# Two sequence-mixing layers, each followed by a sixteen-expert mixture-of-experts layer

A Trainium2 kernel in Tile, and a series of changes to it. Each change is traced through the code, then its result is given.

The kernel keeps 256 tokens of width 1024 in `h` and runs `even()`, `moe(0, False)`, `odd()` and `moe(1, True)` over it. In each `moe`, `gather` multiplies the tokens, split into a high part `xh` and a low part `xl`, by the selection matrix `Pm`, giving seven groups of 128 expert slots in `xg`; `up`, `act`, `turn` and `down` apply the experts, and `scatter` adds the result back into `h` through `PT`. TensorE writes PSUM tiles of the tags `acc` (3 slots), `mm` (2), `tp` (2) and `o` (1), and ScalarE and VectorE evacuate them. Most expert weights stream through ten `slab` buffers, and a conditional `overflow` handles experts with too many tokens. Tile derives every semaphore from the tile accesses, and a tile waits for its slot at its first write.

## The inputs

The reference program's inputs, by name, type and shape:

~~~text
x: float32 [1, 256, 1024]
ev_norm_mix: float32 [1, 1024]
ev_w_in: float32 [1, 1024, 2560]
ev_w_out: float32 [1, 1024, 1024]
s5_lam_re: float32 [1, 16, 64]
s5_lam_im: float32 [1, 16, 64]
s5_log_dt: float32 [1, 16]
s5_b_re: float32 [1, 16, 64, 16]
s5_b_im: float32 [1, 16, 64, 16]
s5_c_re: float32 [1, 16, 16, 64]
s5_c_im: float32 [1, 16, 16, 64]
s5_d: float32 [1, 256]
s5_w_glu: float32 [1, 256, 256]
conv_w: float32 [1, 3, 768]
conv_b: float32 [1, 768]
od_norm_mix: float32 [1, 1024]
od_w_in: float32 [1, 1024, 2340]
od_w_out: float32 [1, 1024, 1024]
moba_q_norm: float32 [1, 64]
moba_k_norm: float32 [1, 64]
nsa_q_norm: float32 [1, 64]
nsa_kcmp_norm: float32 [1, 64]
nsa_ksel_norm: float32 [1, 64]
nsa_kwin_norm: float32 [1, 64]
cmp_pe_k: float32 [1, 32, 64]
cmp_w1_k: float32 [1, 2048, 256]
cmp_w2_k: float32 [1, 256, 64]
cmp_pe_v: float32 [1, 32, 64]
cmp_w1_v: float32 [1, 2048, 256]
cmp_w2_v: float32 [1, 256, 64]
moe_norm: float32 [2, 1024]
moe_w_group: float32 [2, 1024, 4]
moe_b_group: float32 [2, 4]
moe_w_expert: float32 [2, 1024, 16]
moe_b_expert: float32 [2, 16]
moe_w_gate: float32 [2, 16, 1024, 256]
moe_w_up: float32 [2, 16, 1024, 256]
moe_w_down: float32 [2, 16, 256, 1024]
~~~

## The kernel

This version passes the check below. Parts that the changes do not touch are left out, as marked.

~~~python
import math
from contextlib import ExitStack
import concourse.bass as bass
import concourse.tile as tile
from concourse import mybir
from concourse._compat import with_exitstack
F32 = mybir.dt.float32
F32R = mybir.dt.float32r
BF = mybir.dt.bfloat16
I32 = mybir.dt.int32
AF = mybir.ActivationFunctionType
OP = mybir.AluOpType
AX = mybir.AxisListType
EPS = 1e-6
RND = 12582912.0
LOG2E = 1.4426950408889634
LN2H, LN2L = 0.693359375, -2.12194440e-4
EXPC = (1 / 720, 1 / 120, 1 / 24, 1 / 6, 0.5, 1.0, 1.0)
NEG = -1e30
P = 128
_CST = {}
_SML = {}
_S5 = {}
def _table(d, items):
    o = 0
    for n, w in items:
        d[n] = (o, w)
        o += w
    return o
NCST = _table(_CST, [("tri", 128), ("iota", 64), ("cmask", 128), ("m01", 32), ("blk", 128), ("rep", 192), ("bm", 6),
                     ("least", 16), ("sel", 20)])
NSM0 = 8 * 3 + 12 + 32 + 128
NSML = _table(_SML, [("ldt", 8), ("lr", 8), ("li", 8), ("trig", 12), ("gcol", 32), ("ident", 128),
# ... lines 34 to 36 left out
EV_SPLIT = 'vvvvvvvvvvvvvvvvvvvv'
EV_STEPS = '0000000001111111111221111000'
EV_CONV = 'vvvvvv'
OD_SPLIT = 'vvvvvvvvvvvvvvppvvpppvvppppppppppppp'
OD_ORDER = 'T0 S3 C1 M3 E2 Q V-1 D'
EV_OUT_POOL = ()
OD_OUT_POOL = (1, 3, 5, 9, 11, 13)
OD_WAIT = {1: 3, 3: 3, 4: 2, 5: 3, 6: 1, 7: 3}
FIX = 6
OD_SLABS = [(0, 512), (512, 292), (804, 512), (1316, 512), (1828, 512)]
@with_exitstack
def tile_trunk(ctx: ExitStack, tc: tile.TileContext, x, cst, sml, s5c, ev_w_in, ev_w_out, od_w_in, od_w_out,
# ... lines 49 to 51 left out
    cpool = ctx.enter_context(tc.tile_pool(name="consts", bufs=1))
    ring = ctx.enter_context(tc.tile_pool(name="ring", bufs=10))
    big = ctx.enter_context(tc.tile_pool(name="big", bufs=1))
    psum = ctx.enter_context(tc.tile_pool(name="psum", bufs=2, space=bass.MemoryType.PSUM))
    def ps(tag, shape, dt=F32):
        return psum.tile(shape, dt, name=tag, tag=tag, bufs={"acc": 3, "mm": 2, "tp": 2, "o": 1}[tag])
    ctx.enter_context(tc.manual_schedule())
    h = big.tile([P, 2, 1024], F32, name="h")
    S = cpool.tile([P, NSML], F32, name="sml")
    C = cpool.tile([P, NCST], F32, name="cst")
    sy.dma_start(S[:, :NSM0], sml[:, :NSM0])
    def load_x(f):
        v = slice(f * 512, (f + 1) * 512)
        sy.dma_start(h[:, :, v], x[:, v].rearrange("(t p) n -> p t n", p=P))
    load_x(0)
    def cs(n):
        o, w = _CST[n]
        return C[:, o:o + w]
    def sm(n):
        o, w = _SML[n]
        return S[:, o:o + w]
    ident = sm("ident")
    zero = cpool.tile([P, P], BF, name="zero")
    ve.memset(zero, 0.0)
    spare = cpool.tile([P, 1], F32, name="spare")
    ve.memset(spare, 1.0)
    gcol = sm("gcol").rearrange("p (i c) -> p i c", i=4)
    def slab():
        return ring.tile([P, 2048], F32, name="slab")
# ... lines 81 to 92 left out
    def load_od(i):
# ... lines 94 to 100 left out
        return out
    def load_out(src):
        out = []
        for k in range(4):
            s = slab().rearrange("p (c n) -> p c n", c=2)
            sy.dma_start(s, src[k * 2 * P:(k + 1) * 2 * P, :].rearrange("(c p) n -> p c n", p=P))
            out += [s[:, 0], s[:, 1]]
        return out
    def expert(w, l, e):
        return w[l, e] if isinstance(e, int) else w[l, bass.ds(e, 1)].rearrange("o a b -> (o a) b")
    def load_expert(l, e, s=None):
        return [load_half(l, e, m, slab() if s is None else s[m]) for m in range(2)]
    def load_half(l, e, m, s):
        v = s.rearrange("p (k c n) -> p k c n", k=2, c=4)
        for k, w in enumerate((w_gate, w_up)):
            sy.dma_start(v[:, k], expert(w, l, e).rearrange("(p c) f -> p c f", c=8)[:, 4 * m:4 * m + 4])
        return v
# ... lines 118 to 124 left out
    MAGIC = float(0x5F3759DF)
    half = [slice(0, 64), slice(64, 128)]
    def rsq2(pool, y, v, shape, eng=None):
        e = eng or ve
        t = [pool.tile(list(shape), F32, name=f"rsq{i}_{len(shape)}_{shape[-1]}", bufs=2) for i in range(2)]
        e.tensor_scalar(y.bitcast(I32), v.bitcast(I32), -0.5, MAGIC, op0=OP.mult, op1=OP.add)
        e.tensor_scalar(t[0], v, -0.5, None, op0=OP.mult)
        for _ in range(3):
            e.tensor_tensor(t[1], y, y, op=OP.mult)
            e.tensor_tensor(t[1], t[1], t[0], op=OP.mult)
            if eng:
                e.tensor_scalar(t[1], t[1], 1.5, None, op0=OP.add)
                e.tensor_tensor(y, t[1], y, op=OP.mult)
            else:
                e.scalar_tensor_tensor(y, t[1], 1.5, y, op0=OP.add, op1=OP.mult)
    def sumsq(ss, t):
        junk = big.tile([P, 1024], BF, name="junk")
        ac.activation(junk, h[:, t], AF.Square, accum_out=ss[:, t:t + 1])
    def rstd(ss, eng=None):
        rs = big.tile([P, 2], F32, name="rs", bufs=2)
        (eng or ve).tensor_scalar(ss, ss, 1.0 / 1024, EPS, op0=OP.mult, op1=OP.add)
        rsq2(big, rs, ss, (P, 2), eng)
        return rs
    def root_rstd(ss, rs):
        e = [big.tile([P, 2], F32, name=f"rt{i}", bufs=2) for i in range(2)]
        ve.scalar_tensor_tensor(ss[:, 0], ss[:, 1], 1.0 / 1024, ss[:, 0], op0=OP.mult, op1=OP.add)
        ac.activation(e[0], ss[:, 0], AF.Sqrt)
        yield
        ve.reciprocal(rs, e[0])
        ve.tensor_tensor(e[1], rs, rs, op=OP.mult)
        ve.scalar_tensor_tensor(e[1], e[1], -0.5, ss[:, 0], op0=OP.mult, op1=OP.mult)
        ve.scalar_tensor_tensor(rs, e[1], 1.5, rs, op0=OP.add, op1=OP.mult)
    def new_ss():
        return big.tile([P, 2], F32, name="ss", bufs=2)
    def split(hi, lo, src, eng=None):
        ac.activation(hi, src, AF.Copy)
        (eng or ve).tensor_tensor(lo, src, hi.bitcast(F32), op=OP.subtract)
    def copy(i, o, s):
        if i % 2:
            ac.activation(o, s, AF.Copy)
        else:
            ve.tensor_copy(o, s)
    def col(v, c):
        return v[:, c * P:(c + 1) * P]
    def h_T(i):
        xh = big.tile([P, 8, 256], F32R, name="xh")
        xl = big.tile([P, 8, 256], F32R, name="xl")
# ... lines 172 to 188 left out
    def warm(n):
        p = ps("tp", [P, 512])
        for _ in range(n):
            pe.matmul(p.rearrange("p (a n) -> p a n", a=4), zero, zero[:, None, :].to_broadcast([P, 4, P]), start=True,
                      stop=True)
    def late_consts():
        nonlocal identb, trib, cmaskb, onesb, wr
        identb = cpool.tile([P, P], BF, name="identb")
        po.tensor_copy(identb, ident)
        trib = cpool.tile([P, P], BF, name="trib")
        po.tensor_copy(trib, cs("tri"))
        cmaskb = cpool.tile([P, P], BF, name="cmaskb")
        po.tensor_copy(cmaskb, cs("cmask"))
        onesb = cpool.tile([P, P], BF, name="onesb")
# ... lines 203 to 209 left out
    def even():
        with tc.tile_pool(name="even", bufs=1, reuse_waits="tile") as sp:
            order = [("u", 0), ("u", 1)] + [(k, j) for j in range(6) for k in ("xc", "gc", "gb")]
            W, slabs = {}, {}
            def weights(i):
                if i < 20:
                    wh = sp.tile([P, 8, P], F32R, name="w", bufs=6)
                    wl = sp.tile([P, 8, P], F32R, name="w", bufs=6)
                    W[i] = [wh, wl]
                    if i:
                        parts(i, 0, 8)
            def parts(i, a, b):
                wh, wl = W[i][:2]
                split(wh[:, a:b], wl[:, a:b], slabs[i // 4][i % 4][:, a:b], po if EV_SPLIT[i] == 'p' else ve)
# ... lines 224 to 237 left out
            xh, xl, more = h_T(0)
            def mm(i, c0, c1):
                if c0 == 0:
                    W[i].append(ps("mm" if i > 1 else "acc", [P, 256]))
# ... lines 242 to 260 left out
            rB = sp.tile([P, 2, 256], F32, name="rB")
            yh = big.tile([P, 8, 256], F32R, name="yh")
            yl = big.tile([P, 8, 256], F32R, name="yl")
            uT = sp.tile([P, 2, 256], F32, name="uT")
            z = sp.tile([P, 258], F32, name="z")
# ... lines 266 to 271 left out
            for i, (k, j) in enumerate(order):
# ... lines 273 to 288 left out
                elif k == "xc":
                    st["xc"] = sp.tile([P, 256], F32, name="xc")
                    tt(st["xc"], p, rB[:, 1], op=OP.mult)
                elif k == "gc":
                    tt(z[:, 2:], p, st["xc"], op=OP.mult)
                    cv = sp.tile([P, 256], F32, name="cv")
# ... lines 295 to 300 left out
                else:
                    y = sp.tile([P, 256], F32, name="yb", tag="xc")
                    tt(y, p, st["cv"], op=OP.mult)
                    split(yh[:, 2 + j], yl[:, 2 + j], y)
                if i == 17:
                    dense = Dense(lambda: sp.tile([P, 1024], F32R, name="w", bufs=6), 1024,
# ... lines 307 to 315 left out
    class Dense:
        def __init__(s, alloc, n, units, yh, yl, pool):
            s.alloc, s.n, s.units, s.yh, s.yl, s.pool, s.W, s.done = alloc, n, units, yh, yl, pool, {}, 0
        def weights(s, k):
# ... lines 320 to 350 left out
        def add(s, t, f, acc):
# ... lines 352 to 356 left out
            if not t and o:
                x_in["xh"] = big.tile([P, 2, 8, P], F32R, name="xhm", tag="xh")
                first_part(0)
    class S5:
        def __init__(s, sp):
            s.sp = sp
        def first(s):
            sp = s.sp
            s.T = T = lambda n, shape=(P, 8), dt=F32: sp.tile(list(shape), dt, name=n)
# ... lines 366 to 412 left out
        def load(s):
            s.cw = s.sp.tile([P, NS5], F32, name="s5c")
            sy.dma_start(s.cw, s5c)
            s.glu = s.cw[:, _S5["glu"][0]:][:, :_S5["glu"][1]]
        def prep(s):
            T = s.T
# ... lines 419 to 426 left out
            W = T("s5W", (P, 4, 8))
# ... lines 428 to 473 left out
            def cmul(o, a, b):
                tt(y1, a, b2(b[:, 0]), op=OP.mult)
                tt(y2, a, b2(b[:, 1]), op=OP.mult)
                tt(o[:, 0], y1[:, 0], y2[:, 1], op=OP.subtract)
                tt(o[:, 1], y1[:, 1], y2[:, 0], op=OP.add)
# ... lines 479 to 487 left out
            w12 = s.sp.tile([P, 2, 4, 8, 16], F32, name="s5w", tag="s5X")
# ... lines 489 to 501 left out
            E = T("s5E", (P, 2, 8, 64))
# ... lines 503 to 531 left out
            s.Oc = Oc = s.sp.tile([P, 4, 2, 8, 16], F32, name="s5Oc", tag="s5Bc")
# ... lines 533 to 536 left out
        def shuffle(s, uT):
            sp = s.sp
            s.uT = uT
            uS = sp.tile([P, 2, 4, 64], F32, name="uS")
            ve.tensor_copy(uS, uT.rearrange("p i (c s) -> p i s c", s=4))
            s.u4 = u4 = sp.tile([P, 9, 64], F32, name="u4")
# ... lines 543 to 546 left out
        def spread(s, v, i):
            Z = s.Z[i % 2]
            for q in range(2):
                sl, o = slice(64 * q, 64 * q + 64), slice(16 * q, 16 * q + 16)
                copy(1, Z[sl, :, :, o].rearrange("p r a h -> p (r a) h"), v[sl].rearrange("p r a h -> p (r a) h"))
            return Z
        def steps(s, yh, yl):
# ... lines 554 to 556 left out
            def rows(r):
                for q in range(2):
                    sl, o = slice(64 * q, 64 * q + 64), slice(16 * q, 16 * q + 16)
                    copy(q, s.Bk[sl, :, :, o], s.Bc[sl, :, r].rearrange("p k a h -> p a k h"))
# ... lines 561 to 581 left out
            D = sp.tile([P, 2, 8, 64], F32, name="s5D", tag="s5Bk")
            t12 = sp.tile([P, 2, 2, 8, 64], F32, name="s5t", tag="s5ET")
# ... lines 584 to 587 left out
            Z = [s.spread(s.Bc[:, l], l) for l in range(2)]
            yield
            pk = [ps("tp", [P, 4, P]) for _ in range(2)]
            def lag(l):
                for i in range(2):
                    f = lambda v: v[:, 4 * i:4 * i + 4].rearrange("p a h -> p (a h)")
                    pe.matmul(pk[i][:, l], f(Z[l][:, 0]), f(Cb[:, 0]), start=True, stop=False)
                    pe.matmul(pk[i][:, l], f(Z[l][:, 1]), f(Cb[:, 1]), start=False, stop=True)
# ... lines 596 to 619 left out
            X = T("s5X", (P, 2, 8, 65))
# ... lines 621 to 628 left out
            Z = [s.spread(s.Oc[:, t], t) for t in range(2)]
# ... lines 630 to 649 left out
            yT = sp.tile([P, 2, 256], F32, name="s5yT", tag="uS")
# ... lines 651 to 654 left out
            for m in range(2):
# ... lines 656 to 658 left out
                sg = sp.tile([P, 256], F32, name="s5g", tag=f"s5Z{m}")
# ... lines 660 to 663 left out
    def odd():
        with tc.tile_pool(name="odd", bufs=1, reuse_waits="tile") as sp:
            T = lambda n, shape, dt=F32, bufs=1, tag=None: sp.tile(list(shape), dt, name=n, bufs=bufs, tag=tag or n)
# ... lines 667 to 678 left out
            def work():
                for j in list(jobs):
                    if next(j, jobs) is jobs:
                        jobs.remove(j)
# ... lines 683 to 697 left out
            def quantum():
# ... lines 699 to 719 left out
                work()
            def quanta(n):
                for _ in range(n):
                    quantum()
            fl = big.tile([P, 2, 16, 64], F32, name="fl", tag="yh")
# ... lines 725 to 749 left out
            def keys(i):
# ... lines 751 to 753 left out
                N = []
# ... lines 755 to 803 left out
            def plain_values(i):
                o = vm if i == 8 else vsw.rearrange("p t b n -> p t (b n)")
                for t in range(2):
                    ac.activation(o[:, t], acc[i][t][:, 0:256], AF.Copy, scale=rs[:, t:t + 1])
                if i == 2:
                    for t in range(2):
                        ac.activation(gates[:, t].rearrange("p b k g -> p (b k g)"), acc[2][t][:, 256:292], AF.Sigmoid,
                                      scale=rs[:, t:t + 1])
                yield
            E = big.tile([P, 2048], F32, name="early", tag="yl")
# ... lines 814 to 818 left out
            w2 = sm("w2").rearrange("p (i c n) -> p i c n", i=2, c=2)
            po.tensor_copy(w2c, w2.rearrange("p i c n -> p c i n"))
            kcS, vpad = T("kcS", (P, 224), F32R), T("vpad", (96, 2, 6, 64))
            po.memset(kcS.bitcast(F32), 0.0)
            def blocks(i):
                for t in range(2):
                    ac.activation(kd[:, t], heads(acc[i][t])[:, :, None, :].to_broadcast([P, 4, 2, 64]), AF.Copy,
                                  scale=rs[:, t:t + 1])
                yield
                for i in range(2):
                    p = ps("tp", [P, 2, 2, P])
                    for hd in range(2):
                        for t in range(2):
                            pe.transpose(p[:, hd, t], kd[:, t, 2 * i + hd].rearrange("p a d -> p (a d)"), ident)
                    for r in range(2):
                        v = p[half[r]]
                        iv = bass.AP(tensor=v.tensor, offset=v.offset + r, ap=[v.ap[0], [2, 16], [256, 2], [16, 15]])
                        o = fl[half[r], i].rearrange("p s (h n) -> p s h n", h=2)[:, :, :, 0:15]
                        tt(o, iv, pev[half[r], i, :, None, None].to_broadcast([64, 16, 2, 15]), op=OP.add)
                    yield
            def compressed(ph):
                ac.activation(hid, ph, AF.Gelu_apprx_tanh)
                yield
                p = ps("tp", [P, 2, P])
                for c in range(2):
                    pe.transpose(p[:, c], hid[:, c * P:(c + 1) * P], ident)
                ve.tensor_copy(hT, p)
                yield
                p = ps("tp", [P, P])
                for c in range(2):
                    pe.matmul(p, hT[:, c], w2c[:, c].rearrange("p i n -> p (i n)"), start=(c == 0), stop=(c == 1))
                ac.activation(kc, p, AF.Copy)
                css, crs, sq = T("css", (P, 1)), T("crs", (P, 1)), T("csq", (P, 64), tag="hn", bufs=3)
                ac.activation(sq, p[:, 0:64], AF.Square, accum_out=css)
                po.tensor_scalar(css, css, 1.0 / 64, EPS, op0=OP.mult, op1=OP.add)
                rsq2(sp, crs, css, (P, 1), po)
                for _ in range(2):
                    yield
                ts(kn, kc[0:64, None, 0:64].to_broadcast([64, 2, 64]), crs[0:64], None, op0=OP.mult)
                yield
                p = ps("tp", [P, 512])
                pe.transpose(p[:, 0:64], kn.rearrange("p c d -> p (c d)"), ident[0:64, 0:64])
                rep = cs("rep").rearrange("p (h m) -> p h m", h=2)
                for hd in range(2):
                    pe.matmul(p[0:96, 128 + 128 * hd:256 + 128 * hd], rep[:, hd], kc, start=True, stop=True,
                              skip_group_check=True)
                v = p[:, 0:64].rearrange("p (h n) -> p h n", h=2)[:, :, 0:16]
                o = kcS[:, 0:64].rearrange("p (h m n) -> p h m n", h=2, m=2)
                ac.activation(o[:, :, 0], v, AF.Copy, scale=gkc)
                stt(o[:, :, 1], v, gkc, o[:, :, 0].bitcast(F32), op0=OP.mult, op1=OP.subtract)
                for hd in range(2):
                    tt(vpad[:, hd], p[0:96, None, 192 + 128 * hd:256 + 128 * hd].to_broadcast([96, 6, 64]),
                       cs("bm")[0:96, :, None].to_broadcast([96, 6, 64]), op=OP.mult)
                yield
                yield from batch(3)
# ... lines 874 to 877 left out
            def batch(i):
                g0 = 2 * (i - 3)
                sc = T("sc", (P, 2, 2, 6, 16))
                po.memset(sc, 0.0)
                s = T("sb", (P, 2, 2, 2, 16))
                bcg = lambda m: m[:, :, None, :].to_broadcast([P, 2, 2, 16])
                for k in range(2):
                    p = ps("acc", [P, 512])
# ... lines 886 to 922 left out
            U = [{} for _ in units]
            ready = set()
            O = {}
# ... lines 926 to 948 left out
            def maxima(u):
                parts, w, nk = shape(u)
                mx = U[u]["m"] = T("mx", (P, 4), bufs=3)[:, :len(parts)]
                tr(mx[:, :, None], U[u]["s"].rearrange("p (q n) -> p q n", n=w)[:, :, :nk], axis=AX.X, op=OP.max,
                   negate=True)
# ... lines 954 to 984 left out
            def values(u):
# ... lines 986 to 994 left out
                for v in us:
                    for q, (k, b) in enumerate(shape(v)[0]):
                        for c in range(t + 1):
                            ops.append((b, c, k, U[v]["pT"][:, q * nk + c * P:q * nk + (c + 1) * P]))
                first, n = [t == 0] * 2, len(ops)
                for b, c, k, r in sorted(ops, key=lambda x: x[:3]):
                    v = vsw[:, c, b, 64 * k:64 * k + 64] if g < 6 else vm[:, c, (2 * (g - 6) + k) * 64:][:, :64]
                    pe.matmul(o[half[k], t * P:(t + 1) * P], v, r, start=first[k], stop=(g > 5), skip_group_check=True,
                              tile_position=(0, 64 * k))
                    first[k] = False
                if t == 1:
                    if g < 6:
                        for k in range(2):
                            pe.matmul(o[half[k]], vpad[:, k, g], pcT[g][:, k], start=False, stop=True,
                                      skip_group_check=True, tile_position=(0, 64 * k))
                    c = (2 + g) % 8
                    split(yh[:, c], yl[:, c], o)
                    ready.add(g)
            after.update({0: blocks(0), 1: keys(1), 7: keys(7), 2: plain_values(2), 8: plain_values(8)})
            after.update({i: queries(i) for i in (3, 4, 5, 6)})
            quanta(9)
            ph = ps("o", [P, 256])
            for j in range(16):
                for i in range(2):
                    pe.matmul(ph[half[i]], fl[:, i, j], w1[i][j // 8][:, j % 8], start=(j == 0), stop=(j == 15),
                              tile_position=(0, 64 * i))
                if j % 4 == 3:
                    work()
            jobs.append(compressed(ph))
            quanta(4)
            yh = big.tile([P, 8, 256], F32R, name="yh")
            yl = big.tile([P, 8, 256], F32R, name="yl")
            dense, nd = None, 0
            for i in range(-3, nu + 1):
                for c in OD_ORDER.split():
                    if c == 'Q':
                        quanta(3 if i == -3 else 1)
                    elif c == 'D':
                        if dense and nd < 8 and nd in ready:
                            dense.weights(nd + 3)
                            for t in range(2):
                                dense.mm(nd, t, low, nd == 0, nd == 7)
                            nd += 1
                    else:
                        j = i + int(c[1:])
                        if 0 <= j < nu:
                            dict(S=scores, C=scaled, M=maxima, E=exps, T=turned, V=values)[c[0]](j)
                if nq == 36 and not dense and not jobs:
                    wo = load_out(od_w_out)
                    dense = Dense(lambda: wtile()[:, :512], 512,
                                  [((2 + i) % 8, wo[i], o) for o in (0, 512) for i in range(8)], yh, yl,
                                  OD_OUT_POOL)
                    dense.weights(2)
# ... lines 1048 to 1060 left out
    def turn_h(t, c0, n, tag, eng):
        q = ps(tag, [P, 4, P])[:, :n]
        for c in range(n):
            pe.transpose(q[:, c], col(h[:, t], c0 + c), ident)
        copy(eng, x_in["xT"][:, c0:c0 + n, t * P:(t + 1) * P], q)
    def half_sum(t, f):
        if t + f == 0:
            x_in["ss"] = big.tile([P, 2, 2], F32, name="ssm")
        junk = big.tile([P, 1024], BF, name="junk")
        ac.activation(junk[:, :512], h[:, t, f * 512:(f + 1) * 512], AF.Square, accum_out=x_in["ss"][:, f, t:t + 1])
    def first_part(t):
        ac.activation(x_in["xh"][:, t], h[:, t].rearrange("k (c p) -> k c p", c=8), AF.Copy)
    def router_in():
        x_in["xT"] = big.tile([P, 8, 256], F32, name="xT", tag="xl")
        turn_h(0, 0, 4, "mm", 0)
    def moe(l, out_of):
        with tc.tile_pool(name=f"moe{l}", bufs=1, reuse_waits="tile") as sp:
            T = lambda n, shape, dt=F32, bufs=1: sp.tile(list(shape), dt, name=n, bufs=bufs)
            tt, ts, tr, stt = ve.tensor_tensor, ve.tensor_scalar, ve.tensor_reduce, ve.scalar_tensor_tensor
            gcl = gcol[:, 2 + l]
            Gs = T("Gs", (P, 2, 192), F32R)
            po.memset(Gs.bitcast(F32), 0.0)
            L = T("L", (P, 2, 20))
            rb = sm("rb").rearrange("p (l n) -> p l n", l=2)[:, l]
            pT = T("pT", (P, 2, P))
            xl = big.tile([P, 2, 8, P], F32R, name="xlm", tag="yh")
            def lo(t, e):
                v = h[:, t].rearrange("k (c p) -> k c p", c=8)
                e.tensor_tensor(xl[:, t], v, xh[:, t].bitcast(F32), op=OP.subtract)
            def logits(t):
                part = ps("acc", [P, P])
                for c in range(8):
                    o, g = 20 * (8 * l + c), 32 * (c % 4)
                    pe.matmul(part[g:g + 32], wr[:, o:o + 32], xT[:, c, t * P:(t + 1) * P], start=(c < 4), stop=(c > 3),
                              tile_position=(0, g))
                copy(t, pT[:, t], part)
            ss, xT, xh = x_in["ss"], x_in["xT"], x_in["xh"]
            turn_h(0, 4, 4, "mm", 1)
            half_sum(1, 1)
            turn_h(1, 0, 4, "tp", 0)
            turn_h(1, 4, 2, "tp", 0)
            turn_h(1, 6, 2, "acc", 1)
            ve.tensor_scalar(ss[:, 0], ss[:, 0], 1.0 / 1024, EPS, op0=OP.mult, op1=OP.add)
            rs = big.tile([P, 2], F32, name="rs", bufs=2)
            root = root_rstd(ss, rs)
            next(root)
            logits(0)
            for _ in root:
                pass
            logits(1)
            first_part(1)
            for t in range(2):
                p = ps("tp", [P, 20])
                pe.matmul(p, pT[:, t], cs("sel"), start=True, stop=True)
                ve.scalar_tensor_tensor(L[:, t], p, rs[:, t:t + 1], rb, op0=OP.mult, op1=OP.add)
            gl = L[:, :, 0:4]
            el = L[:, :, 4:20].rearrange("p t (g e) -> p t g e", g=4)
# ... lines 1118 to 1129 left out
            M = T("M", (P, 2, 4, 4), BF)
# ... lines 1131 to 1134 left out
            pc = ps("mm", [P, 3, 16])
            pe.matmul(pc[:, 0], trib, Mf[:, 0], start=True, stop=True)
            pe.matmul(pc[:, 1], onesb, Mf[:, 0], start=True, stop=False)
            pe.matmul(pc[:, 1], trib, Mf[:, 1], start=False, stop=True)
            for t in range(2):
                pe.matmul(pc[:, 2], onesb, Mf[:, t], start=(t == 0), stop=(t == 1))
# ... lines 1141 to 1146 left out
            def places(a, b):
                n, w = b - a, 64 if a < 12 else 32
                o = 64 * a if a < 12 else 768 + 32 * (a - 12)
                for t in range(2):
                    v = sl[:, t, a:b] if a < FIX else sd[:, t, a - FIX:b - FIX]
                    tt(Pm[:, t, o:o + n * w].rearrange("p (e s) -> p e s", e=n), v[:, :, None].to_broadcast([P, n, w]),
                       cs("iota")[:, None, 0:w].to_broadcast([P, n, w]), op=OP.is_equal)
            def turned(o, v):
                x = T("turned", (P, 2, nd, nd))
                tt(x, Q[:, None].to_broadcast([P, 2, nd, nd]), v[:, :, None, :].to_broadcast([P, 2, nd, nd]), op=OP.mult)
                tr(o[:, :, :, None], x, axis=AX.X, op=OP.add)
            def arrange():
                n, key, r, b = T("n", (P, 16)), T("key", (P, nd)), T("r", (P, nd)), T("b", (P, nd))
                io = lambda i: cs("iota")[:, i:i + nd]
                ve.tensor_copy(n, pc[:, 2])
                stt(key, n[:, FIX:], 16.0, io(0), op0=OP.mult, op1=OP.add)
                x = T("order", (P, nd, nd))
                tt(x, key[:, :, None].to_broadcast([P, nd, nd]), key[:, None, :].to_broadcast([P, nd, nd]), op=OP.is_gt)
                tr(r[:, :, None], x, axis=AX.X, op=OP.add)
                ts(b, r, 3.5, 32.0, op0=OP.is_lt, op1=OP.mult)
                stt(r, b, 10.0 / 32, r, op0=OP.mult, op1=OP.add)
                tt(Q, io(3)[:, :, None].to_broadcast([P, nd, nd]), r[:, None, :].to_broadcast([P, nd, nd]), op=OP.is_equal)
                tt(x, Q, io(FIX - 1)[:, None, :].to_broadcast([P, nd, nd]), op=OP.mult)
                tr(key[:, :, None], x, axis=AX.X, op=OP.add)
                ve.tensor_copy(ids, key)
                turned(sd, sl[:, :, FIX:])
                tt(n[:, FIX:], n[:, FIX:], b, op=OP.add)
                tr(nmax, n, axis=AX.X, op=OP.max)
                ve.tensor_copy(slx, sl)
                tt(slx[:, :, FIX:], slx[:, :, FIX:], b[:, None, :].to_broadcast([P, 2, nd]), op=OP.add)
            places(0, 4)
            lo(1, ve)
            lo(0, ve)
            O, Gf = T("O", (P, 2, 2, 4, 4)), T("G", (P, 2, 16))
            def gate_values():
                gm, ge = T("gm", (P, 2, 1)), T("ge", (P, 2, 4))
                tr(gm, gl, axis=AX.X, op=OP.max)
                tt(ge, gl, gm.to_broadcast([P, 2, 4]), op=OP.subtract)
                for t in range(2):
                    stt(O[:, 0, t], re[:, t], 0.5, ogb[:, t], op0=OP.is_lt, op1=OP.mult)
                tt(O[:, 1], M, O[:, 0], op=OP.subtract)
                Of = O.rearrange("p k t g e -> p k t (g e)")
                ov, m = T("ov", (P, 2, 2, 16)), T("m", (P, 2, 2))
                tt(ov, Of, L[:, None, :, 4:20].to_broadcast([P, 2, 2, 16]), op=OP.mult)
                tr(m[:, :, :, None], ov, axis=AX.X, op=OP.add)
                w = T("w", (P, 4, 2))
                tt(w[:, 0], m[:, 1], m[:, 0], op=OP.subtract)
                ac.activation(ge, ge, AF.Exp)
                ac.activation(w[:, 0], w[:, 0], AF.Exp)
                tr(w[:, 1, :, None], ge, axis=AX.X, op=OP.add)
                ts(w[:, 2], w[:, 0], 1.0, None, op0=OP.add)
                tt(w[:, 1], w[:, 1], w[:, 2], op=OP.mult)
                ve.reciprocal(w[:, 2], w[:, 1])
                tt(w[:, 3], w[:, 2], w[:, 0], op=OP.mult)
                tt(ov, Of, w[:, 2:4, :, None].to_broadcast([P, 2, 2, 16]), op=OP.mult)
                tt(Gf, ov[:, 0], ov[:, 1], op=OP.add)
                Gp = T("Gp", (P, 2, 16))
                ve.tensor_copy(Gp[:, :, 0:FIX], Gf[:, :, 0:FIX])
                turned(Gp[:, :, FIX:], Gf[:, :, FIX:])
                for o, v in ((0, Gp), (32, rs[:, :, None])):
                    n = v.shape[2]
                    ve.tensor_copy(Gs[:, :, o:o + n], v)
                    tt(Gs[:, :, o + n:o + 2 * n], v, Gs[:, :, o:o + n].bitcast(F32), op=OP.subtract)
            gs, rsl = T("gs", (P, 7)), T("rsl", (P, 7))
            PT = T("PT", (P, 7, 2, P), F32R)
            pair = lambda t, j: Pm[:, t, P * j:P * j + P]
            def gates():
                places(12, 16)
                p = ps("tp", [P, 512])
                for j in range(7):
                    for t in range(2):
                        pe.matmul(p[:, 34 * j:34 * j + 192], pair(t, j), Gs[:, t], start=(t == 0), stop=(t == 1))
                for k in range(2):
                    v = p[64 * k:64 * k + 64]
                    d = bass.AP(tensor=v.tensor, offset=v.offset + k, ap=[v.ap[0], [36, 6], [16, 2]])
                    tr(gs[64 * k:64 * k + 64, 0:6, None], d, axis=AX.X, op=OP.add)
                for k in range(4):
                    v = p[32 * k:32 * k + 32]
                    d = bass.AP(tensor=v.tensor, offset=v.offset + 34 * 6 + 12 + k, ap=[v.ap[0], [1, 1], [16, 2]])
                    tr(gs[32 * k:32 * k + 32, 6:7, None], d, axis=AX.X, op=OP.add)
                d = bass.AP(tensor=p.tensor, offset=p.offset + 32, ap=[p.ap[0], [34, 7], [1, 2]])
                tr(rsl[:, :, None], d, axis=AX.X, op=OP.add)
                tt(gs, gs, rsl, op=OP.mult)
            xgs = {}
            def gather(g, c0, c1):
                if c0 == 0:
                    xgs[g] = T("xg", (P, 8, 256), bufs=2)
                n_ = 256 if g < 3 else 128
                p = [ps("tp" if c - c0 < 4 else "acc", [P, 512]).rearrange("p (d n) -> p d n", d=2)[:, :, :n_]
                     for c in range(c0, c1, 2)]
                for n, t, v in ((0, 0, xh), (0, 1, xh), (1, 1, xl), (1, 0, xl)):
                    for c in range(c0, c1):
                        b, d = divmod(c - c0, 2)
                        pe.matmul(p[b][:, d], v[:, t, c], Pm[:, t, 256 * g:256 * g + n_],
                                  start=(n + d + t == 0), stop=(n == 1 and t == 0), skip_group_check=True)
                for c in range(c0, c1):
                    b, d = divmod(c - c0, 2)
                    w = gcl[:, c:c + 1]
                    if b % 2 == 0:
                        ac.activation(xgs[g][:, c, :n_], p[b][:, d], AF.Copy, scale=w)
                    else:
                        ts(xgs[g][:, c, :n_], p[b][:, d], w, None, op0=OP.mult)
            def ptrans(g):
                p = ps("tp", [P, 2, 2, P])
                n = 2 if g < 3 else 1
                for jj in range(n):
                    for t in range(2):
                        pe.transpose(p[:, jj, t], pair(t, 2 * g + jj).bitcast(F32), ident)
                ac.activation(PT[:, 2 * g:2 * g + n], p[:, :n], AF.Copy)
            wgu, wd, pgu, ys = {}, {}, {}, {}
            who = {}
            def of(j):
                if j not in who:
                    a, b = (2 * j, 2 * j + 2) if j < 6 else (12, 16)
                    who[j] = [i if i < FIX else nc.values_load(ids[0:1, i - FIX:i - FIX + 1], min_val=FIX, max_val=15,
                                                               engines=(mybir.EngineType.SP,)) for i in range(a, b)]
                return who[j]
            spare_slabs = lambda: [T(f"slab{i}", (P, 2048)) for i in range(4)]
            def loads(j):
                if j == 2:
                    x = spare_slabs()
                    wgu[j] = [load_expert(l, e, x[2 * k:2 * k + 2]) for k, e in enumerate(of(j))]
                elif j == 4:
                    wgu[j] = [load_expert(l, of(j)[0])]
                    wgu[6] = [[load_half(l, e, 0, x)] for e, x in zip(of(6), spare_slabs())]
                    wgu[j].append(load_expert(l, of(j)[1]))
                elif j == 6:
                    for k, e in enumerate(of(j)):
                        wgu[j][k].append(load_half(l, e, 1, slab()))
                elif j < 7:
                    wgu[j] = [load_expert(l, e) for e in of(j)]
            def downs(j):
                wd[j] = load_down(l, of(j))
            def up(j, c0=0, c1=8):
                if c0 == 0:
                    pgu[j] = ps("mm", [P, 2, 256])
                p = pgu[j]
                n = len(wgu[j])
                w = P // n
                for c in range(c0, c1):
                    for k in range(n):
                        o = P * (j % 2) + w * k
                        pe.matmul(p[w * k:w * k + w], xgs[j // 2][:, c, o:o + w], wgu[j][k][c // 4][:, :, c % 4],
                                  start=(c == 0), stop=(c == 7), tile_position=(0, w * k))
            def act(j):
                p = pgu.pop(j)
                si = T("si", (P, 256), bufs=2)
                ac.activation(si, p[:, 0], AF.Silu, scale=rsl[:, j:j + 1])
                a = T("act", (P, 2, P), bufs=2)
                ve.scalar_tensor_tensor(a, p[:, 1].rearrange("k (p c) -> k c p", c=2), gs[:, j:j + 1],
                                        si.rearrange("k (p c) -> k c p", c=2), op0=OP.mult, op1=OP.mult)
                return a
            def turn(j, a):
                pt = ps("tp", [P, 2, P])
                for c in range(2):
                    pe.transpose(pt[:, c], a[:, c], ident)
                aT = T("aT", (P, 2, P), bufs=2)
                ve.tensor_copy(aT, pt)
                return aT
            def down(j, f):
                if f == 0:
                    ys[j] = [big.tile([P, 2, 512], F32R, name=n + "p", tag=n) for n in ("xl", "yl")]
                py = ps("acc" if f else "o", [P, 512])
                n = len(wd[j])
                w = P // n
                for c in range(2):
                    for k in range(n):
                        v = slice(w * k, w * k + w)
                        pe.matmul(py[v], aT[:, c, v], wd[j][k][:, c, f * 512:(f + 1) * 512],
                                  start=(c == 0), stop=(c == 1), tile_position=(0, w * k))
                split(ys[j][0][:, f], ys[j][1][:, f], py)
            def scatter(j, f, q=None, first=True, last=True):
                yh, yl = ys[j]
                q = q or [ps("acc", [P, 512]) for t in range(2)]
                for n, v in enumerate((yh, yl)):
                    for t in range(2):
                        pe.matmul(q[t], PT[:, j, t], v[:, f], start=(first and n == 0), stop=(last and n == 1))
                for t in range(2 * last):
                    v = h[:, t, f * 512:(f + 1) * 512]
                    tt(v, v, q[t], op=OP.add)
                    if out_of and j == 6:
                        sy.dma_start(out[t * P:(t + 1) * P, f * 512:(f + 1) * 512], v)
                return q
            warm(2)
            loads(0)
            loads(1)
            downs(0)
            loads(2)
            gather(0, 0, 8)
            up(0)
            arrange()
            gate_values()
            up(1, 0, 4)
            places(4, 6)
            places(6, 12)
            gates()
            ptrans(0)
            downs(1)
            cnt = nc.values_load(nmax[0:1, 0:1], min_val=0, max_val=288)
            with tc.If(cnt > 64):
                overflow(sp, l, xT, slx, Gf, rs, T("xg", (P, 8, 256), bufs=2))
            a = act(0)
            up(1, 4, 8)
            for j in range(6):
                g = j // 2
                more = j % 2 == 0
                if j:
                    loads(j + 2)
                    downs(j + 1)
                    up(j + 1)
                aT = turn(j, a)
                if j:
                    scatter(j - 1, 0)
                a = act(j + 1)
                if more:
                    gather(g + 1, 0, 4)
                down(j, 0)
                if j:
                    scatter(j - 1, 1)
                down(j, 1)
                if more:
                    gather(g + 1, 4, 8)
                else:
                    ptrans(g + 1)
            q = [scatter(5, 0, None, True, False)]
            aT = turn(6, a)
            q.append(scatter(5, 1, [ps("mm", [P, 512]) for t in range(2)], True, False))
            down(6, 0)
            down(6, 1)
            for f in range(2):
                scatter(6, f, q[f], False, True)
    def overflow(sp, l, xT, sl, Gf, rs, xfree):
        T = lambda n, shape, dt=F32, bufs=1: sp.tile(list(shape), dt, name=n, bufs=bufs)
        tt = ve.tensor_tensor
        G2 = T("G2", (P, 2, 16))
        ve.scalar_tensor_tensor(G2, sl, 65.0, Gf, op0=OP.is_ge, op1=OP.mult)
        tt(G2, G2, rs[:, :, None].to_broadcast([P, 2, 16]), op=OP.mult)
        for c in range(8):
            ve.tensor_scalar(xT[:, c], xT[:, c], gcol[:, 2 + l, c:c + 1], None, op0=OP.mult)
        with tc.For_i(0, 16, 1) as e:
            fw = [big.tile([P, 2048], F32, name="fw0", tag="yl"), xfree.rearrange("p c n -> p (c n)")]
            for k, src in enumerate((w_gate, w_up)):
                po.dma_start(fw[k], src[l, bass.ds(e, 1)].rearrange("o (p c) f -> (o p) (c f)", c=8))
            aTs = []
            for t in range(2):
                p = ps("acc", [P, 2, 256])
                for k in range(2):
                    for c in range(8):
                        pe.matmul(p[:, k], xT[:, c, t * P:(t + 1) * P], fw[k][:, c * 256:(c + 1) * 256],
                                  start=(c == 0), stop=(c == 7))
                si = T("si", (P, 256), bufs=2)
                ac.activation(si, p[:, 0], AF.Silu, scale=rs[:, t:t + 1])
                act = T("act", (P, 2, P), bufs=2)
                ve.scalar_tensor_tensor(act, p[:, 1].rearrange("k (p c) -> k c p", c=2),
                                        G2[:, t, bass.ds(e, 1)], si.rearrange("k (p c) -> k c p", c=2),
                                        op0=OP.mult, op1=OP.mult)
                pt = ps("tp", [P, 2, P])
                for c in range(2):
                    pe.transpose(pt[:, c], act[:, c], ident)
                aT = T("aT", (P, 2, P), bufs=2)
                ve.tensor_copy(aT, pt)
                aTs.append(aT)
            fd = big.tile([P, 2048], F32, name="fd", tag="yl")
            po.dma_start(fd, w_down[l, bass.ds(e, 1)].rearrange("o (p c) d -> (o p) (c d)", c=2))
            for t in range(2):
                for f in range(2):
                    py = ps("acc", [P, 512])
                    for c in range(2):
                        pe.matmul(py, aTs[t][:, c], fd[:, c * 1024 + f * 512:c * 1024 + (f + 1) * 512],
                                  start=(c == 0), stop=(c == 1))
                    v = h[:, t, f * 512:(f + 1) * 512]
                    tt(v, v, py, op=OP.add)
    even()
    moe(0, False)
    odd()
    moe(1, True)
def _layout(i):
    import numpy as np
# ... lines 1425 to 1428 left out
    def hid(v):
        return v.reshape(*v.shape[:-1], P, 8).swapaxes(-1, -2).reshape(v.shape)
    def put(a, table, name, v):
        o, w = table[name]
        a[:, o:o + w] = np.asarray(v, z).reshape(P, w)
# ... lines 1434 to 1458 left out
    put(sml, _SML, "gain", np.stack([np.tile(f[n_][0], 2) for n_ in (
# ... lines 1460 to 1487 left out
def kernel(**inputs):
# ... lines 1489 to 1493 left out
    for name, a in _layout(inputs).items():
        a = np.ascontiguousarray(a)
        arrays[f"in_{name}_dram"] = a
        args.append(nc.dram_tensor(f"in_{name}_dram", a.shape, mybir.dt.from_np(a.dtype), kind="ExternalInput").ap())
    args.append(nc.dram_tensor("out_0_dram", (256, 1024), F32, kind="ExternalOutput").ap())
# ... lines 1499 to 1503 left out
~~~

## The check

Each version is built for the chip and then run in the instruction-level simulator with its race detector on. The run must end, and the outputs must be finite and agree with the reference within bounds. A version can fail by a data race (a PSUM bank conflict among them), a semaphore race, a deadlock, NaN or inf, wrong values, a read of memory that it has not written, or a refusal by the build. The simulator fills memory that was never written with NaN and refuses most reads of bytes that still belong to an earlier tile. Tile gives a tile its slot at its first write; tiles of one tag take their slots in the order in which the code first writes them, while other ready work may be reordered; a deadlock over slots is found when the kernel is built.

## Change 1, to the kernel above

~~~diff
--- before.py
+++ after.py
@@ -1228,21 +1228,26 @@
                 tr(rsl[:, :, None], d, axis=AX.X, op=OP.add)
                 tt(gs, gs, rsl, op=OP.mult)
             xgs = {}
-            def gather(g, c0, c1):
+            first_of, width = (0, 2, 5), (256, 384, 256)
+            group = lambda j: (j > 1) + (j > 4)
+            def gather(g, c0, c1, tags=("tp", "tp")):
                 if c0 == 0:
-                    xgs[g] = T("xg", (P, 8, 256), bufs=2)
-                n_ = 256 if g < 3 else 128
-                p = [ps("tp" if c - c0 < 4 else "acc", [P, 512]).rearrange("p (d n) -> p d n", d=2)[:, :, :n_]
-                     for c in range(c0, c1, 2)]
-                for n, t, v in ((0, 0, xh), (0, 1, xh), (1, 1, xl), (1, 0, xl)):
-                    for c in range(c0, c1):
-                        b, d = divmod(c - c0, 2)
-                        pe.matmul(p[b][:, d], v[:, t, c], Pm[:, t, 256 * g:256 * g + n_],
-                                  start=(n + d + t == 0), stop=(n == 1 and t == 0), skip_group_check=True)
+                    xgs[g] = T("xg", (P, 8, 384))
+                o, n_ = P * first_of[g], width[g]
+                k = 512 // n_
+                p = [ps(tags[i % 2], [P, 512])[:, :k * n_].rearrange("p (d n) -> p d n", d=k)
+                     for i in range((c1 - c0) // k)]
+                ops = [(n, t, v, c) for n, t, v in ((0, 0, xh), (0, 1, xh), (1, 1, xl), (1, 0, xl)) for c in range(c0, c1)]
+                if g:
+                    ops.sort(key=lambda x: (x[3] - c0) // k)
+                for n, t, v, c in ops:
+                    b, d = divmod(c - c0, k)
+                    pe.matmul(p[b][:, d], v[:, t, c], Pm[:, t, o:o + n_],
+                              start=(n + d + t == 0), stop=(n == 1 and t == 0), skip_group_check=True)
                 for c in range(c0, c1):
-                    b, d = divmod(c - c0, 2)
+                    b, d = divmod(c - c0, k)
                     w = gcl[:, c:c + 1]
-                    if b % 2 == 0:
+                    if (c // 2 if k > 1 else c) % 2 == 0:
                         ac.activation(xgs[g][:, c, :n_], p[b][:, d], AF.Copy, scale=w)
                     else:
                         ts(xgs[g][:, c, :n_], p[b][:, d], w, None, op0=OP.mult)
@@ -1285,8 +1290,8 @@
                 w = P // n
                 for c in range(c0, c1):
                     for k in range(n):
-                        o = P * (j % 2) + w * k
-                        pe.matmul(p[w * k:w * k + w], xgs[j // 2][:, c, o:o + w], wgu[j][k][c // 4][:, :, c % 4],
+                        o = P * (j - first_of[group(j)]) + w * k
+                        pe.matmul(p[w * k:w * k + w], xgs[group(j)][:, c, o:o + w], wgu[j][k][c // 4][:, :, c % 4],
                                   start=(c == 0), stop=(c == 7), tile_position=(0, w * k))
             def act(j):
                 p = pgu.pop(j)
@@ -1344,12 +1349,10 @@
             downs(1)
             cnt = nc.values_load(nmax[0:1, 0:1], min_val=0, max_val=288)
             with tc.If(cnt > 64):
-                overflow(sp, l, xT, slx, Gf, rs, T("xg", (P, 8, 256), bufs=2))
+                overflow(sp, l, xT, slx, Gf, rs)
             a = act(0)
             up(1, 4, 8)
             for j in range(6):
-                g = j // 2
-                more = j % 2 == 0
                 if j:
                     loads(j + 2)
                     downs(j + 1)
@@ -1358,16 +1361,23 @@
                 if j:
                     scatter(j - 1, 0)
                 a = act(j + 1)
-                if more:
-                    gather(g + 1, 0, 4)
+                if j == 0:
+                    gather(1, 0, 2)
+                elif j == 3:
+                    gather(2, 0, 4)
                 down(j, 0)
                 if j:
                     scatter(j - 1, 1)
+                else:
+                    gather(1, 2, 4)
                 down(j, 1)
-                if more:
-                    gather(g + 1, 4, 8)
-                else:
-                    ptrans(g + 1)
+                if j == 0:
+                    gather(1, 4, 6)
+                    gather(1, 6, 8)
+                elif j == 3:
+                    gather(2, 4, 8)
+                if j % 2:
+                    ptrans(j // 2 + 1)
             q = [scatter(5, 0, None, True, False)]
             aT = turn(6, a)
             q.append(scatter(5, 1, [ps("mm", [P, 512]) for t in range(2)], True, False))
@@ -1375,7 +1385,7 @@
             down(6, 1)
             for f in range(2):
                 scatter(6, f, q[f], False, True)
-    def overflow(sp, l, xT, sl, Gf, rs, xfree):
+    def overflow(sp, l, xT, sl, Gf, rs):
         T = lambda n, shape, dt=F32, bufs=1: sp.tile(list(shape), dt, name=n, bufs=bufs)
         tt = ve.tensor_tensor
         G2 = T("G2", (P, 2, 16))
@@ -1384,16 +1394,17 @@
         for c in range(8):
             ve.tensor_scalar(xT[:, c], xT[:, c], gcol[:, 2 + l, c:c + 1], None, op0=OP.mult)
         with tc.For_i(0, 16, 1) as e:
-            fw = [big.tile([P, 2048], F32, name="fw0", tag="yl"), xfree.rearrange("p c n -> p (c n)")]
+            ps2 = [ps("acc", [P, 2, 256]) for t in range(2)]
             for k, src in enumerate((w_gate, w_up)):
-                po.dma_start(fw[k], src[l, bass.ds(e, 1)].rearrange("o (p c) f -> (o p) (c f)", c=8))
+                fw = big.tile([P, 2048], F32, name="fw", tag="yl")
+                po.dma_start(fw, src[l, bass.ds(e, 1)].rearrange("o (p c) f -> (o p) (c f)", c=8))
+                for t in range(2):
+                    for c in range(8):
+                        pe.matmul(ps2[t][:, k], xT[:, c, t * P:(t + 1) * P], fw[:, c * 256:(c + 1) * 256],
+                                  start=(c == 0), stop=(c == 7))
             aTs = []
             for t in range(2):
-                p = ps("acc", [P, 2, 256])
-                for k in range(2):
-                    for c in range(8):
-                        pe.matmul(p[:, k], xT[:, c, t * P:(t + 1) * P], fw[k][:, c * 256:(c + 1) * 256],
-                                  start=(c == 0), stop=(c == 7))
+                p = ps2[t]
                 si = T("si", (P, 256), bufs=2)
                 ac.activation(si, p[:, 0], AF.Silu, scale=rs[:, t:t + 1])
                 act = T("act", (P, 2, P), bufs=2)
~~~

The change regroups `gather` into widths of 256, 384 and 256 columns with one `xg` buffer, puts its PSUM tiles on `tp`, and makes `overflow` load `fw` one matrix at a time. Two things are to be checked: whether each `tp` tile of `gather(0, 0, 8)` can get its slot at its first matmul, and whether every `up` reading `xg` precedes the `gather` that overwrites it.

`gather(0, 0, 8)` uses the default `tags=("tp", "tp")`. With `width[0]` = 256, `k = 512 // n_` is 2, so 8 // 2 = 4 tiles of tag `tp` are built, and `ps` gives that tag 2 slots. `if g:` is false for group 0, so `ops` keeps the (n, t) pair outermost and c from 0 to 7 inside. The first pass opens tile 0 at c = 0 and tile 1 at c = 2. At c = 4 it needs tile 2, with 0 slots left.

Tiles 0 and 1 are freed by evacuations that need the fourth pass, n = 1 and t = 0. Those matmuls stand behind the one for c = 4, and `tc.manual_schedule()` makes TensorE issue its instructions in the order in which the kernel wrote them. The circle is closed: tile 2 waits for a slot, the slot for an evacuation, the evacuation for a fourth-pass matmul, and that matmul for tile 2's. `up(0)` is behind it too, so the weight slabs it reads stay held.

The `xg` order is sound: `up(1, 4, 8)` precedes `gather(1, 0, 2)`, and `up(4)` in trip 3 precedes `gather(2, 0, 4)`. The build still deadlocks.

Verdict: it deadlocks.

Result: the version deadlocked.

~~~text
DeadlockException: Deadlock detected!
Tile tp_1590 (needed by I-1596, InstMatmult from kernel.py::1245) is waiting for a slot of tag 'tp' (without tag= or offset=, a tile's tag is its name) of pool 'psum' (bufs=2); all of that tag's slots are held by tp_1588, tp_1589.
Tile slab_1746 (needed by I-1747, InstDMACopy from kernel.py::122) is waiting for a slot of tag 'slab' (without tag= or offset=, a tile's tag is its name) of pool 'ring' (bufs=10); all of that tag's slots are held by slab_1547, slab_1550, slab_1553, slab_1556, slab_1559, slab_1562, slab_1565, slab_1568, slab_1571, slab_1573.
If the tiles on a line above must be live at the same time, raise bufs= for their tag or give some of them another tag.
  line 1510, in kernel: with tile.TileContext(nc) as tc:
~~~

## Change 2, to the kernel above

This one passes the check and is taken as given; a later change starts from it.

~~~diff
--- before.py
+++ after.py
@@ -825,6 +825,7 @@
                     ac.activation(kd[:, t], heads(acc[i][t])[:, :, None, :].to_broadcast([P, 4, 2, 64]), AF.Copy,
                                   scale=rs[:, t:t + 1])
                 yield
+                yield
                 for i in range(2):
                     p = ps("tp", [P, 2, 2, P])
                     for hd in range(2):
@@ -852,7 +853,7 @@
                 ac.activation(sq, p[:, 0:64], AF.Square, accum_out=css)
                 po.tensor_scalar(css, css, 1.0 / 64, EPS, op0=OP.mult, op1=OP.add)
                 rsq2(sp, crs, css, (P, 1), po)
-                for _ in range(2):
+                for _ in range(3):
                     yield
                 ts(kn, kc[0:64, None, 0:64].to_broadcast([64, 2, 64]), crs[0:64], None, op0=OP.mult)
                 yield
@@ -1021,7 +1022,7 @@
                 if j % 4 == 3:
                     work()
             jobs.append(compressed(ph))
-            quanta(4)
+            quanta(5)
             yh = big.tile([P, 8, 256], F32R, name="yh")
             yl = big.tile([P, 8, 256], F32R, name="yl")
             dense, nd = None, 0
@@ -1095,11 +1096,13 @@
                               tile_position=(0, g))
                 copy(t, pT[:, t], part)
             ss, xT, xh = x_in["ss"], x_in["xT"], x_in["xh"]
+            lo(0, po)
             turn_h(0, 4, 4, "mm", 1)
             half_sum(1, 1)
             turn_h(1, 0, 4, "tp", 0)
             turn_h(1, 4, 2, "tp", 0)
             turn_h(1, 6, 2, "acc", 1)
+            first_part(1)
             ve.tensor_scalar(ss[:, 0], ss[:, 0], 1.0 / 1024, EPS, op0=OP.mult, op1=OP.add)
             rs = big.tile([P, 2], F32, name="rs", bufs=2)
             root = root_rstd(ss, rs)
@@ -1108,7 +1111,6 @@
             for _ in root:
                 pass
             logits(1)
-            first_part(1)
             for t in range(2):
                 p = ps("tp", [P, 20])
                 pe.matmul(p, pT[:, t], cs("sel"), start=True, stop=True)
@@ -1176,7 +1178,6 @@
                 tt(slx[:, :, FIX:], slx[:, :, FIX:], b[:, None, :].to_broadcast([P, 2, nd]), op=OP.add)
             places(0, 4)
             lo(1, ve)
-            lo(0, ve)
             O, Gf = T("O", (P, 2, 2, 4, 4)), T("G", (P, 2, 16))
             def gate_values():
                 gm, ge = T("gm", (P, 2, 1)), T("ge", (P, 2, 4))
@@ -1232,17 +1233,16 @@
                 if c0 == 0:
                     xgs[g] = T("xg", (P, 8, 256), bufs=2)
                 n_ = 256 if g < 3 else 128
-                p = [ps("tp" if c - c0 < 4 else "acc", [P, 512]).rearrange("p (d n) -> p d n", d=2)[:, :, :n_]
-                     for c in range(c0, c1, 2)]
-                for n, t, v in ((0, 0, xh), (0, 1, xh), (1, 1, xl), (1, 0, xl)):
+                p = [ps("tp", [P, 2, 256])[:, :, :n_] for c in range(c0, c1, 2)]
+                for n, t, v in ((0, 0, xh), (0, 1, xh), (1, 0, xl), (1, 1, xl)):
                     for c in range(c0, c1):
                         b, d = divmod(c - c0, 2)
                         pe.matmul(p[b][:, d], v[:, t, c], Pm[:, t, 256 * g:256 * g + n_],
-                                  start=(n + d + t == 0), stop=(n == 1 and t == 0), skip_group_check=True)
+                                  start=(n + d + t == 0), stop=(n + t == 2), skip_group_check=True)
                 for c in range(c0, c1):
                     b, d = divmod(c - c0, 2)
                     w = gcl[:, c:c + 1]
-                    if b % 2 == 0:
+                    if b == 0:
                         ac.activation(xgs[g][:, c, :n_], p[b][:, d], AF.Copy, scale=w)
                     else:
                         ts(xgs[g][:, c, :n_], p[b][:, d], w, None, op0=OP.mult)
@@ -1332,7 +1332,8 @@
             loads(1)
             downs(0)
             loads(2)
-            gather(0, 0, 8)
+            gather(0, 0, 4)
+            gather(0, 4, 8)
             up(0)
             arrange()
             gate_values()
@@ -1341,12 +1342,12 @@
             places(6, 12)
             gates()
             ptrans(0)
+            up(1, 4, 8)
             downs(1)
             cnt = nc.values_load(nmax[0:1, 0:1], min_val=0, max_val=288)
             with tc.If(cnt > 64):
                 overflow(sp, l, xT, slx, Gf, rs, T("xg", (P, 8, 256), bufs=2))
             a = act(0)
-            up(1, 4, 8)
             for j in range(6):
                 g = j // 2
                 more = j % 2 == 0
~~~

## Change 3, on top of change 2

~~~diff
--- before.py
+++ after.py
@@ -1355,11 +1355,13 @@
                     loads(j + 2)
                     downs(j + 1)
                     up(j + 1)
+                else:
+                    gather(1, 0, 4)
                 aT = turn(j, a)
                 if j:
                     scatter(j - 1, 0)
                 a = act(j + 1)
-                if more:
+                if j and more:
                     gather(g + 1, 0, 4)
                 down(j, 0)
                 if j:
~~~

The change issues `gather(1, 0, 4)` before `turn(0, a)` in the first iteration of the expert loop, leaving the later gathers in place. Two things are to be checked: whether the `xg` slot that `gather(1, 0, 4)` writes is free of reads by `up(1, 4, 8)` and of use by `overflow`, and whether the `tp` tiles of `gather` and `turn` obtain slots in their new order.

`xg` has `bufs=2`. Its tiles are first written in this order: `xgs[0]` by the first gather, the tile passed to `overflow` inside `tc.If(cnt > 64)`, then `xgs[1]` by `gather(1, 0, 4)`. The last reads of `xgs[0]` are those of `up(1, 4, 8)`, which in the version it starts from already stands before `downs(1)` and the `If`. The `overflow` tile is used only inside that `If`. So both slots have all their accesses issued before the moved call, and `xgs[1]` waits on nothing later. Its columns 256 to 511 of `Pm` come from `places(4, 6)` and `places(6, 12)`, also earlier, and its first reader is `up(2)` in trip 1.

The moved call opens 2 `tp` tiles, the whole of the tag. The users just before it, in `gates`, `ptrans(0)` and `overflow`, have their evacuations issued before it. `gather` issues its own evacuations, ScalarE for `b == 0` and VectorE otherwise, before `turn(0, a)` asks for a `tp` slot. They wait for the 16 matmuls ahead of them and for the `xg` slot. `act(0)` in front of them waits for `up(0)` and for `rsl` and `gs` from `gates`, all issued earlier, so no wait points forward.

Verdict: it passes the check.

Result: the version passed the check.

## Change 4, to the kernel above

~~~diff
--- before.py
+++ after.py
@@ -1228,21 +1228,26 @@
                 tr(rsl[:, :, None], d, axis=AX.X, op=OP.add)
                 tt(gs, gs, rsl, op=OP.mult)
             xgs = {}
-            def gather(g, c0, c1):
+            first_of, width = (0, 2, 5), (256, 384, 256)
+            group = lambda j: (j > 1) + (j > 4)
+            def gather(g, c0, c1, tags=("tp", "tp")):
                 if c0 == 0:
-                    xgs[g] = T("xg", (P, 8, 256), bufs=2)
-                n_ = 256 if g < 3 else 128
-                p = [ps("tp" if c - c0 < 4 else "acc", [P, 512]).rearrange("p (d n) -> p d n", d=2)[:, :, :n_]
-                     for c in range(c0, c1, 2)]
-                for n, t, v in ((0, 0, xh), (0, 1, xh), (1, 1, xl), (1, 0, xl)):
-                    for c in range(c0, c1):
-                        b, d = divmod(c - c0, 2)
-                        pe.matmul(p[b][:, d], v[:, t, c], Pm[:, t, 256 * g:256 * g + n_],
-                                  start=(n + d + t == 0), stop=(n == 1 and t == 0), skip_group_check=True)
+                    xgs[g] = T("xg", (P, 8, 384))
+                o, n_ = P * first_of[g], width[g]
+                k = 512 // n_
+                p = [ps(tags[i % 2], [P, 512])[:, :k * n_].rearrange("p (d n) -> p d n", d=k)
+                     for i in range((c1 - c0) // k)]
+                ops = [(n, t, v, c) for n, t, v in ((0, 0, xh), (0, 1, xh), (1, 1, xl), (1, 0, xl)) for c in range(c0, c1)]
+                if g:
+                    ops.sort(key=lambda x: (x[3] - c0) // k)
+                for n, t, v, c in ops:
+                    b, d = divmod(c - c0, k)
+                    pe.matmul(p[b][:, d], v[:, t, c], Pm[:, t, o:o + n_],
+                              start=(n + d + t == 0), stop=(n == 1 and t == 0), skip_group_check=True)
                 for c in range(c0, c1):
-                    b, d = divmod(c - c0, 2)
+                    b, d = divmod(c - c0, k)
                     w = gcl[:, c:c + 1]
-                    if b % 2 == 0:
+                    if (c // 2 if k > 1 else c) % 2 == 0:
                         ac.activation(xgs[g][:, c, :n_], p[b][:, d], AF.Copy, scale=w)
                     else:
                         ts(xgs[g][:, c, :n_], p[b][:, d], w, None, op0=OP.mult)
@@ -1285,8 +1290,8 @@
                 w = P // n
                 for c in range(c0, c1):
                     for k in range(n):
-                        o = P * (j % 2) + w * k
-                        pe.matmul(p[w * k:w * k + w], xgs[j // 2][:, c, o:o + w], wgu[j][k][c // 4][:, :, c % 4],
+                        o = P * (j - first_of[group(j)]) + w * k
+                        pe.matmul(p[w * k:w * k + w], xgs[group(j)][:, c, o:o + w], wgu[j][k][c // 4][:, :, c % 4],
                                   start=(c == 0), stop=(c == 7), tile_position=(0, w * k))
             def act(j):
                 p = pgu.pop(j)
@@ -1332,7 +1337,7 @@
             loads(1)
             downs(0)
             loads(2)
-            gather(0, 0, 8)
+            gather(0, 0, 8, ("tp", "acc"))
             up(0)
             arrange()
             gate_values()
@@ -1344,12 +1349,10 @@
             downs(1)
             cnt = nc.values_load(nmax[0:1, 0:1], min_val=0, max_val=288)
             with tc.If(cnt > 64):
-                overflow(sp, l, xT, slx, Gf, rs, T("xg", (P, 8, 256), bufs=2))
+                overflow(sp, l, xT, slx, Gf, rs)
             a = act(0)
             up(1, 4, 8)
             for j in range(6):
-                g = j // 2
-                more = j % 2 == 0
                 if j:
                     loads(j + 2)
                     downs(j + 1)
@@ -1358,16 +1361,23 @@
                 if j:
                     scatter(j - 1, 0)
                 a = act(j + 1)
-                if more:
-                    gather(g + 1, 0, 4)
+                if j == 0:
+                    gather(1, 0, 2)
+                elif j == 3:
+                    gather(2, 0, 4)
                 down(j, 0)
                 if j:
                     scatter(j - 1, 1)
+                else:
+                    gather(1, 2, 4)
                 down(j, 1)
-                if more:
-                    gather(g + 1, 4, 8)
-                else:
-                    ptrans(g + 1)
+                if j == 0:
+                    gather(1, 4, 6)
+                    gather(1, 6, 8)
+                elif j == 3:
+                    gather(2, 4, 8)
+                if j % 2:
+                    ptrans(j // 2 + 1)
             q = [scatter(5, 0, None, True, False)]
             aT = turn(6, a)
             q.append(scatter(5, 1, [ps("mm", [P, 512]) for t in range(2)], True, False))
@@ -1375,7 +1385,7 @@
             down(6, 1)
             for f in range(2):
                 scatter(6, f, q[f], False, True)
-    def overflow(sp, l, xT, sl, Gf, rs, xfree):
+    def overflow(sp, l, xT, sl, Gf, rs):
         T = lambda n, shape, dt=F32, bufs=1: sp.tile(list(shape), dt, name=n, bufs=bufs)
         tt = ve.tensor_tensor
         G2 = T("G2", (P, 2, 16))
@@ -1384,16 +1394,17 @@
         for c in range(8):
             ve.tensor_scalar(xT[:, c], xT[:, c], gcol[:, 2 + l, c:c + 1], None, op0=OP.mult)
         with tc.For_i(0, 16, 1) as e:
-            fw = [big.tile([P, 2048], F32, name="fw0", tag="yl"), xfree.rearrange("p c n -> p (c n)")]
+            ps2 = [ps("acc", [P, 2, 256]) for t in range(2)]
             for k, src in enumerate((w_gate, w_up)):
-                po.dma_start(fw[k], src[l, bass.ds(e, 1)].rearrange("o (p c) f -> (o p) (c f)", c=8))
+                fw = big.tile([P, 2048], F32, name="fw", tag="yl")
+                po.dma_start(fw, src[l, bass.ds(e, 1)].rearrange("o (p c) f -> (o p) (c f)", c=8))
+                for t in range(2):
+                    for c in range(8):
+                        pe.matmul(ps2[t][:, k], xT[:, c, t * P:(t + 1) * P], fw[:, c * 256:(c + 1) * 256],
+                                  start=(c == 0), stop=(c == 7))
             aTs = []
             for t in range(2):
-                p = ps("acc", [P, 2, 256])
-                for k in range(2):
-                    for c in range(8):
-                        pe.matmul(p[:, k], xT[:, c, t * P:(t + 1) * P], fw[k][:, c * 256:(c + 1) * 256],
-                                  start=(c == 0), stop=(c == 7))
+                p = ps2[t]
                 si = T("si", (P, 256), bufs=2)
                 ac.activation(si, p[:, 0], AF.Silu, scale=rs[:, t:t + 1])
                 act = T("act", (P, 2, P), bufs=2)
~~~

The change regroups `gather` into widths of 256, 384 and 256 columns with one `xg` buffer, alternates `tp` and `acc` in the first gather, and makes `overflow` load `fw` one matrix at a time. Two things are to be checked: whether all `up` reads of `xg` are issued before the next group overwrites it, and whether the interleaved matmuls of `gather(0, 0, 8)` have enough PSUM slots.

`T("xg", (P, 8, 384))` has one buffer, so a group's first evacuation waits for the last reader of the group before. Group 0 is read by `up(0)` and the two calls for j = 1; `up(1, 4, 8)` stands before the loop, `gather(1, 0, 2)` inside trip 0. Group 1 is read for j = 2, 3 and 4, and `up(j + 1)` issues `up(4)` at the top of trip 3, ahead of `gather(2, 0, 4)`. Each overwrite waits only for matmuls issued earlier.

`gather(0, 0, 8, ("tp", "acc"))` builds four tiles: two of the 2 `tp` slots and two of the 3 `acc` slots. All four can stay open through the interleaved passes, since earlier tiles of both tags have all their accesses issued before. Every later call opens two `tp` tiles and issues their evacuations itself.

In `overflow`, both tiles of `ps2` fit `acc`, and each `fw` has its 16 matmuls issued before the next takes `yl`. At k = 1, `start=(c == 0)` meets a bank whose k = 0 sums are complete; the Trainium skill's page on PSUM says it clears bits, not data.

Verdict: it passes the check.

Result: the version passed the check.
